# A change to a kernel

A Trainium2 kernel in raw Bass. Each change is traced through the code before it is run; then its result is given, and at the end why.

## The inputs

From the reference program:

~~~python
D_MODEL = 1024
BATCH = 1
SEQ = 256
DEPTH = 1
RET_HEADS = 4
RET_DK = 128
RET_DV = 256
RET_CHUNK = 128
ROPE_BASE = 10000.0
ATT_PATTERNS = ((128, 1), (512, 4), (2048, 16))
ATT_GROUPS = 3
ATT_HEADS_PER_GROUP = 4
ATT_HEADS = ATT_GROUPS * ATT_HEADS_PER_GROUP
ATT_DH = 128
ATT_QBLOCK = 128
REL_BUCKETS = 32
REL_MAX_EXACT = REL_BUCKETS // 2
REL_MAX_DIST = 2048
N_EXPERTS = 32
TOP_K = 4
D_EXPERT = D_MODEL
SWIGLU_LIMIT = 7.0
SWIGLU_ALPHA = 1.702
MOE_BLOCK = 128
EPS = 1e-6
GN_EPS = 1e-5
RET_QK_W = RET_HEADS * RET_DK
RET_V_W = RET_HEADS * RET_DV
ATT_W = ATT_HEADS * ATT_DH
ATT_OUT_W = ATT_HEADS_PER_GROUP * ATT_DH
IN_SPLITS = (RET_QK_W, RET_QK_W, RET_V_W, RET_V_W, ATT_W, ATT_W, ATT_W, D_MODEL, D_MODEL)
IN_W = 9728
DEPTH_2 = 2
N_MIXERS = 2
HEAD_DIM = 64
N_MIX_HEADS = 12
W_MIX = N_MIX_HEADS * HEAD_DIM
N_MEM_HEADS = 4
W_MEM = N_MEM_HEADS * HEAD_DIM
N_MEM = 256
GMLP_CHUNK = 128
MOBA_BLOCK = 256
MOBA_TOPK = 3
MOBA_Q_BLOCK = 64
LN_EPS = 1e-5
def setup_inputs(seed=0):
    out = dict(first_inputs(seed))
    for name, value in second_inputs(seed + 1).items():
        if name != "x":
            out[name + "_2"] = value
    return out
def setup_inputs(seed=0):
    import zlib
    import numpy as np
    out = dict(_drawn_inputs(seed))
    spreads = {}
    factors = {'g_mix': 4.208,
     'rel_bias': 5.609,
     'g_ffn': 3.565,
     'b_router': 5.51,
     'b_mlp1': 8.0,
     'b_mlp2': 45.157,
     'g_final': 2.715,
     'a_ln_v_g_2': 89.906,
     'a_ln_v_b_2': 91.574,
     'a_b_s_2': 8.948,
     'mem_2': 2.758,
     'w_mem_kv_2': 2.694}
    for name, (base, spread) in spreads.items():
        noise = np.random.default_rng([zlib.crc32(name.encode()), seed]).standard_normal(out[name].shape)
        drawn = base * np.exp(spread * noise) if base else spread * noise
        out[name] = __import__('jax').numpy.asarray(drawn.astype(out[name].dtype))
    for name, factor in factors.items():
        out[name] = (out[name] * factor).astype(out[name].dtype)
    return out
~~~

## The kernel

This version passes the check below. Parts that the changes do not touch are left out, as marked.

~~~python
import math
from contextlib import ExitStack
import numpy as np
import concourse.bass as bass
from concourse import mybir
FP32 = mybir.dt.float32
F32R = mybir.dt.float32r
I32 = mybir.dt.int32
ALU = mybir.AluOpType
ACT = mybir.ActivationFunctionType
AX = mybir.AxisListType
P = 128
S = 256
T = S // P
D = 1024
KC = D // P
N = 512
# ... lines 18 to 28 left out
HEADS, DH = 12, 64
# ... lines 30 to 34 left out
SLOT = 2048
RING = 12
BANKS = 8
WIDE = 256
UNIT = SLOT // 2
BUFFERS = 4
# ... lines 41 to 70 left out
    half = RDK // 2
# ... lines 72 to 90 left out
class Job:
    def __init__(self, name, by, slots, units):
        self.name, self.by, self.slots, self.units = name, by, slots, units
        self.index = self.bank = self.freed = self.before = self.hi = None
        self.apart = False
class Jobs:
    def __init__(self, banks):
        self.banks, self.turn = list(banks), 0
        self.list, self.by_name, self.counts, self.last_in = [], {}, {"act": 0, "dve": 0}, {}
        self.jobs = self.highs = self.parts = self.taken = 0
        self.slots, self.units, self.released, self.raw_released = [], [], {}, {}
        self.takes = {}
    def _slot(self, kind, src):
# ... lines 104 to 108 left out
        parts = 2 if kind == "wide" else -(-k * n // UNIT)
        new = list(range(len(self.units), len(self.units) + parts))
        for part in range(parts):
# ... lines 112 to 115 left out
    def rows(self, w, col, n=N):
        per = SLOT // n
# ... lines 118 to 121 left out
    def raw(self, src):
        return [self._slot("raw", src)]
    def add(self, name, by, slots=(), bank=None, high=False):
        job = Job(name, by, list(slots), [u for q in slots for u in self.slots[q][2]])
        job.index = self.jobs
        self.jobs += 1
        if bank is None:
            bank = self.banks[self.turn % len(self.banks)]
            self.turn += 1
        job.bank, job.before = bank, self.last_in.get(bank)
        self.last_in[bank] = job
        self.counts[by] += 1
        job.freed = self.counts[by]
        if high:
            self.highs += 1
            job.hi = self.highs
        self.list.append(job)
        self.by_name[name] = job
        self._release(job)
        return job
# ... lines 142 to 150 stand in the diff
        self.raw_released[slots[-1]] = ("taken", self.taken)
    def _release(self, job):
        for u in job.units[:-1]:
            if u not in self.released:
                self.parts += 1
                self.released[u] = ("part", self.parts)
        if job.units:
            self.released[job.units[-1]] = ("full", job.index + 1)
        for q in job.slots:
            if self.slots[q][0] == "raw":
                if q == job.slots[-1]:
                    self.raw_released[q] = ("full", job.index + 1)
# ... lines 163 to 165 left out
    def full(self, name):
        return self.by_name[name].index + 1
    def sequence(self):
        passed = 0
        head = [n for n, job in enumerate(self.list) if 0 in job.units][0]
        def split(u):
            yield "split", u
            for job in self.takes.get(u, ()):
                yield "take", job
        raw = [n for n, job in enumerate(self.list[:head]) if job.slots]
        start = raw[-1] if raw else head - 1
        for n, job in enumerate(self.list):
# ... lines 178 to 184 stand in the diff
                shared = len(job.units) - BUFFERS
                if job.name[-1] == "0":
                    before = job.units[:shared]
                else:
                    before, after = job.units[shared:-1], job.units[-1:]
            for part in (before, after):
                for u in part:
                    if u == passed:
                        passed += 1
                        if u + BUFFERS < len(self.units):
                            yield from split(u + BUFFERS)
                if part is before and job.index is not None:
                    yield "job", job
class Stream:
    def __init__(self, nc, sem, jobs, ring, ring_slots, high, low):
        self.nc, self.jobs, self.ring, self.ring_slots, self.high, self.low = nc, jobs, ring, ring_slots, high, low
        self.full, self.part, self.taken = sem("full"), sem("part_done"), sem("slot_taken")
        self.freed = {"act": sem("freed_by_act"), "dve": sem("freed_by_dve")}
        self.slot_here = [sem(f"slot_here{k}") for k in range(ring_slots)]
        self.hi_ready, self.lo_ready = sem("hi_ready"), sem("lo_ready")
    def wait_tensor(self, eng, release):
        which, n = release
        eng.wait_ge({"full": self.full, "part": self.part, "taken": self.taken}[which], n)
    def wait_freed(self, eng, name):
        job = self.jobs.by_name[name]
        eng.wait_ge(self.freed[job.by], job.freed)
    def wait_here(self, eng, q):
        eng.wait_ge(self.slot_here[q % self.ring_slots], 16 * (q // self.ring_slots + 1))
    def load(self, sp, q):
        kind, src, _ = self.jobs.slots[q]
        if q >= self.ring_slots:
            old = q - self.ring_slots
            if self.jobs.slots[old][0] == "raw":
                self.wait_tensor(sp, self.jobs.raw_released[old])
            else:
                sp.wait_ge(self.lo_ready, self.jobs.slots[old][2][-1] + 1)
        k, n = src.shape[1], src.shape[2]
        at = (q % self.ring_slots) * SLOT
        sp.dma_start(self.ring[:, at:at + k * n].rearrange("p (k n) -> p k n", n=n), src).then_inc(self.slot_here[q % self.ring_slots], 16)
    def views(self, u):
        q, part, chunks, n = self.jobs.units[u]
        at = (q % self.ring_slots) * SLOT
        if self.jobs.slots[q][0] == "wide":
            raw = self.ring[:, at:at + SLOT].rearrange("p (k n) -> p k n", k=KC)[:, :, P * part:P * part + P]
            return raw, *(b[:, u % BUFFERS, :].rearrange("p (k n) -> p k n", k=KC) for b in (self.high, self.low))
        raw = self.ring[:, at + UNIT * part:at + UNIT * part + chunks * n]
        return raw, self.high[:, u % BUFFERS, 0:chunks * n], self.low[:, u % BUFFERS, 0:chunks * n]
    def split_high(self, act, u):
        raw, hi, _ = self.views(u)
        self.wait_here(act, self.jobs.units[u][0])
        if u >= BUFFERS:
            self.wait_tensor(act, self.jobs.released[u - BUFFERS])
        self.nc.scalar.copy(hi, raw).then_inc(self.hi_ready, 1)
    def split_low(self, dve, u):
        raw, hi, lo = self.views(u)
        dve.wait_ge(self.hi_ready, u + 1)
        self.nc.vector.tensor_tensor(lo, raw, hi.bitcast(FP32), ALU.subtract).then_inc(self.lo_ready, 1)
    def start(self, pe, job):
        if job.before is not None:
            pe.wait_ge(self.freed[job.before.by], job.before.freed)
    def natural(self, pe, jobs, outs, xh, xl, ready=None):
        units = jobs[0].units
# ... lines 247 to 251 left out
        per = self.jobs.units[units[0]][2]
        for u, tiles, final in passes:
# ... lines 254 to 268 left out
            if final and u != units[-1]:
                last.then_inc(self.part, 1)
    def transposed(self, pe, job, bank, xh, xl):
        for a, u in enumerate(job.units):
# ... lines 273 to 279 left out
            last.then_inc(self.full if u == job.units[-1] else self.part, 1)
# ... lines 281 to 302 left out
def mixer(nc, M, A, scratch):
    x_sb, bank, small = M["x"], M["bank"], M["small"]
    ctx = ExitStack()
    RING_MIX = 4
    base = M["base"]
    arena = ctx.enter_context(nc.sbuf_tensor("mixer_arena", [P, 18944], FP32))
    M = dict(M, mixer=ctx.enter_context(nc.sbuf_tensor("mixer_consts", [P, TABLE_W["mixer"]], FP32)))
    ring = ctx.enter_context(nc.sbuf_tensor("mixer_ring", [P, RING_MIX * SLOT], FP32))
    high = ctx.enter_context(nc.sbuf_tensor("mixer_w_hi", [P, BUFFERS, UNIT], F32R))
    low = ctx.enter_context(nc.sbuf_tensor("mixer_w_lo", [P, BUFFERS, UNIT], F32R))
    xh = ctx.enter_context(nc.sbuf_tensor("mixer_x_hi", [P, 2 * KC, S], F32R))
    xl = ctx.enter_context(nc.sbuf_tensor("mixer_x_lo", [P, 2 * KC, S], F32R))
    rows_mod = free(base, 0, 4, D)
# ... lines 316 to 323 left out
    rv = free(arena, 4096, T, D)
    sig = free(arena, 4096, T, D)
    rg = free(arena, 6144, T, D)
    akT = free(arena, 8192, AG * AH, S)
    g_ffn_row = free(arena, 8192, D)
    nT = free(arena, 11264, KC, S)
    hT = free(arena, 0, KC, S)
    av = free(arena, 11264, T, AG * AH * ADH)
    probsT = free(arena, 14336, 2, 2 * AG, P)
    tab = arena[0:AH, 14336:14336 + AG * TAB].rearrange("p (g n) -> p g n", g=AG)
    sT = free(arena, 14336, 2, 2, P)
# ... lines 335 to 341 stand in the diff
    negmax, mx2, lsum, rsum = small[:, 80:82], free(small, 84, 2, 2), free(small, 88, 2, 2), small[:, 92:94]
    rows16, b12 = arena[0:4 * KC, 4096:4096 + P], M["b12"]
    columns = free(small, 96, 3 * KC)
    g_col, shift_b, scale_b = columns[:, 0:KC], columns[:, KC:2 * KC], columns[:, 2 * KC:3 * KC]
    shift, scale, scale_1 = (free(small, 120 + KC * n, KC) for n in range(3))
# ... lines 347 to 354 stand in the diff
            g, j = ada_left.pop(0)
            ada_piece(g, j)
            if j == 3:
                jobs.add(f"ada{g}", "dve", bank=BANKS - 1)
    jobs.add("cT", "act")
    for g in range(AG):
        jobs.add(f"tab{g}", "act")
    for t in range(T):
        for half in range(2):
# ... lines 364 to 372 stand in the diff
    for n in range(2):
        for t in range(T):
            jobs.add(f"rT{n}{t}", "act")
# ... lines 376 to 378 left out
    units = [(h, t) for h in range(RH) for t in range(T)]
# ... lines 380 to 383 left out
    for what, col in (("aq", 3072), ("ak", 4608)):
# ... lines 385 to 399 left out
    for u in range(len(units) + 1):
# ... lines 401 to 408 left out
        if filler:
            for _ in range(2 if u == 1 else 1):
                name, by, w, col = filler.pop(0)
                jobs.pair(name, by, jobs.rows(w, col))
            if u == 1:
                jobs.add("ao0", "dve", high=True)
        elif u == len(units) - 1:
            for n in range(4, 8):
                jobs.add(f"mod{n}", "act")
        some_ada()
    assert not filler and not ada_left
    for half in range(2):
        jobs.pair(f"to{half}", "dve", jobs.rows(A["w_att_o"][0], N * half))
    for n in range(8, 12):
        jobs.add(f"mod{n}", "dve" if n in (8, 9) else "act")
    for t in range(T):
        for half in range(2):
            jobs.add(f"mT{t}{half}", "dve", high=True)
    for half in range(2):
        jobs.pair(f"wo{half}", "dve", jobs.rows(A["w_o"][0], N * half))
    with ctx:
        def sem(name):
            return ctx.enter_context(nc.semaphore("mix_" + name))
        stream = Stream(nc, sem, jobs, ring, RING_MIX, high, low)
        full, freed_by_act, freed_by_dve = stream.full, stream.freed["act"], stream.freed["dve"]
        wait_freed, xh_ready, ga_applied = stream.wait_freed, sem("xh_ready"), sem("ga_applied")
        const_here, table_here, x_here, tiny_here, rel_here = sem("const_here"), sem("table_here"), sem("x_here"), sem("tiny_here"), sem("rel_here")
        columns_ready, hx_high, hx_low, scale_ready, h_value = sem("columns_ready"), sem("hx_high"), sem("hx_low"), sem("scale_ready"), sem("h_value")
# ... lines 437 to 444 left out
        def high_places(job, b, parts=None):
            parts = xh if parts is None else parts
# ... lines 447 to 454 left out
        def _(sp):
            sp.dma_start(rows16[0:KC, :], A["c"][0].rearrange("(k p) -> k p", p=P)).then_inc(tiny_here, 16)
            sp.dma_start(rows16[KC:2 * KC, :], A["g_mix"][0].rearrange("(k p) -> k p", p=P)).then_inc(tiny_here, 16)
            sp.dma_start(rows16[2 * KC:4 * KC, :], A["b_ada"][0, 0:2 * D].rearrange("(k p) -> k p", p=P)).then_inc(tiny_here, 16)
            sp.dma_start(M["common"][:, :], A["table_common"]).then_inc(const_here, 16)
            sp.dma_start(x_sb[:, :, :], A["x"][0].rearrange("(t p) d -> p t d", p=P)).then_inc(x_here, 16)
            for q in range(len(jobs.slots)):
                stream.load(sp, q)
                if q == 8:
                    sp.dma_start(M["mixer"][:, :], A["table_mixer"]).then_inc(table_here, 16)
                    sp.dma_start(M["b12"][:, :], A["b_ada"][0].rearrange("(k n) -> k n", n=N)).then_inc(table_here, 16)
        @block.gpsimd
        def _(pool):
# ... lines 468 to 473 left out
            pool.wait_ge(hx_low, KC)
# ... lines 475 to 478 left out
            pool.dma_start(g_ffn_row.unsqueeze(1), A["g_ffn"][0:1, :].partition_broadcast(P)).then_inc(ffn_row_here, 16)
            pool.wait_ge(ffn_row_here, 16)
        @block.scalar
        def _(act):
# ... lines 483 to 488 left out
            for what, job in jobs.sequence():
                if what == "split":
                    stream.split_high(act, job)
# ... lines 492 to 496 left out
                if job.hi:
                    act.wait_ge(full, job.index + 1)
                    dst, src = high_places(job, b)
# ... lines 500 to 510 stand in the diff
                        nc.scalar.activation(M["var8"], M["var8"], ACT.Sqrt).then_inc(ret_root_ready, 1)
                    continue
                if name == "tab0":
# ... lines 514 to 517 left out
                if name == "cT":
                    nc.scalar.copy(columns, b[:, KC:4 * KC]).then_inc(columns_ready, 1)
                    last = nc.scalar.activation(cs, b[:, 0:KC], ACT.Silu)
                elif name.startswith("nT"):
                    t, half = int(name[2]), int(name[3])
                    last = nc.scalar.copy(nT[:, 4 * half:4 * half + 4, P * t:P * t + P], b.rearrange("p (k s) -> p k s", k=4))
                elif name.startswith("tab"):
                    last = nc.scalar.copy(tab[:, int(name[3:]), :], b[0:AH, 0:TAB])
                elif name.startswith("mod"):
                    n = int(name[3:])
                    dst = rows_mod[:, {4: 0, 6: 1, 10: 3}[n - n % 2], N * (n % 2):N * (n % 2) + N]
                    last = nc.scalar.copy(dst, b)
                elif name.startswith("rv"):
                    n, t = int(name[2]), int(name[4])
                    last = nc.scalar.copy(rv[:, t, N * n:N * n + N], b)
                elif name.startswith("rT"):
                    n, t = int(name[2]), int(name[3])
                    last = nc.scalar.copy(qkT[:, n, :, P * t:P * t + P], b.rearrange("p (h s) -> p h s", h=RH))
                elif name.startswith("rg"):
# ... lines 537 to 541 left out
                elif name.startswith("ak"):
                    n = int(name[2:])
                    last = nc.scalar.copy(akT[:, 2 * n:2 * n + 2, :], b.rearrange("p (a s) -> p a s", a=2))
# ... lines 545 to 555 left out
                elif name[:2] in ("sa", "sb"):
                    u = int(name[2:])
                    h, t = units[u]
                    w, part = P * (t + 1), "ab".index(name[1])
# ... lines 560 to 569 left out
        def _(dve):
            step = Chain(dve, dve_step)
            wait_freed(dve, "cT")
            dve.wait_ge(squares_ready, T)
            nc.vector.tensor_scalar(rstd, sumsq, 1.0 / D, EPS, ALU.mult, ALU.add).then_inc(mean_ready, 1)
# ... lines 575 to 577 left out
            for t in range(T):
                nc.vector.tensor_scalar(hnat[:, t, :], x_sb[:, t, :], rstd[:, t:t + 1], None, ALU.mult).then_inc(h_ready, 1)
            dve.wait_ge(columns_ready, 1)
            step.mark(nc.vector.tensor_scalar(scale_1, scale_b, 1.0, None, ALU.add))
            wait_freed(dve, "cT")
            cos, sin = const(M, "cos", T, 64), const(M, "sin", T, 64)
            decay = const(M, "decay", 2, RH, P)
            def divide(u):
# ... lines 586 to 590 left out
                nc.vector.tensor_scalar(pr, pr, rsum[:, u % 2:u % 2 + 1], None, ALU.mult).then_inc(probs_ready, 1)
            def take(job):
                g, j = int(job.name[3]), int(job.name[5])
                at = (job.slots[0] % RING_MIX) * SLOT
                stream.wait_here(dve, job.slots[0])
                for k in range(2):
                    rows, c = ring[:, at + D * k:at + D * k + D], cs[:, 2 * j + k:2 * j + k + 1]
                    if j + k == 0:
                        if g > 2:
                            dve.wait_ge(full, jobs.full(f"ada{g - 1}"))
                        step(nc.vector.tensor_scalar(ada_sums[g], rows, c, None, ALU.mult))
                        continue
                    if k == 0:
                        dve.wait_ge(stream.taken, job.freed - 1)
# ... lines 605 to 607 left out
                    else:
                        ins.then_inc(stream.taken, 1)
            for what, job in jobs.sequence():
# ... lines 611 to 618 left out
                if job.hi:
                    dve.wait_ge(full, job.index + 1)
                    dve.wait_ge(xh_ready, job.hi)
                    dst, src = high_places(job, b, xl)
                    nc.vector.tensor_tensor(dst, src, high_places(job, b)[0].bitcast(FP32), ALU.subtract).then_inc(freed_by_dve, 1)
# ... lines 624 to 626 left out
                if job.by != "dve":
                    if name[:2] == "ga":
                        half, t = int(name[2]), int(name[4])
                        cols = slice(N * half, N * half + N)
                        wait_freed(dve, f"ro{half}t{t}")
                        wait_freed(dve, name)
                        nc.vector.tensor_tensor(m1[:, t, cols], m1[:, t, cols], sig[:, t, cols], ALU.mult).then_inc(ga_applied, 1)
                    if name[:2] == "sb":
                        u = int(name[2:])
                        w = P * (units[u][1] + 1)
                        ba = bank[jobs.by_name[f"sa{u}"].bank].rearrange("p (g k) -> p g k", k=S)[:, :, 0:w]
                        dve.wait_ge(full, jobs.full(name))
                        step.mark(nc.vector.tensor_reduce(mx2[:, u % 2, 0:1], ba, AX.XY, ALU.max))
                        step(nc.vector.tensor_reduce(mx2[:, u % 2, 1:2], b[:, 0:w], AX.X, ALU.max))
                        nc.vector.tensor_reduce(negmax[:, u % 2:u % 2 + 1], mx2[:, u % 2, :], AX.X, ALU.max, negate=True).then_inc(max_ready, 1)
                        if u < 2:
                            divide(u)
# ... lines 644 to 652 stand in the diff
                    step.sync()
                    nc.vector.tensor_tensor(scale_1, b[:, 0:KC], scale_1, ALU.add).then_inc(freed_by_dve, 1)
# ... lines 655 to 673 stand in the diff
                    dve.wait_ge(full, job.index + 1)
                    half = N * (n % 2)
                    dve.wait_ge(ffn_row_here, 16)
                    dst, row = rows_mod[:, 2, :], g_ffn_row
                    nc.vector.scalar_tensor_tensor(dst[:, half:half + N], b, 1.0, row[:, half:half + N], ALU.add, ALU.mult).then_inc(freed_by_dve, 1)
                    continue
                if name[:2] in ("rq", "rk"):
                    i, t = "qk".index(name[1]), int(name[3])
                    dve.wait_ge(full, job.index + 1)
                    if T * i + t:
                        dve.wait_ge(rot_ready, T * i + t)
                    else:
# ... lines 686 to 688 left out
                    c1 = cos[:, t, :].unsqueeze(1).to_broadcast([P, RH, 64])
                    s1 = sin[:, t, :].unsqueeze(1).to_broadcast([P, RH, 64])
                    lo, hi = rot[:, t, i, :, 0:64], rot[:, t, i, :, 64:128]
                    step.mark(nc.vector.tensor_tensor(lo, v[:, :, 0:64], c1, ALU.mult))
                    step.mark(nc.vector.tensor_tensor(hi, v[:, :, 0:64], s1, ALU.mult))
                    step.mark(nc.vector.tensor_tensor(rtmp[:, 0], v[:, :, 64:128], s1, ALU.mult))
                    nc.vector.tensor_tensor(rtmp[:, 1], v[:, :, 64:128], c1, ALU.mult).then_inc(freed_by_dve, 1)
                    step.sync()
                    dve.wait_ge(freed_by_dve, job.freed)
# ... lines 698 to 700 left out
                if name.startswith("rs"):
# ... lines 702 to 705 left out
                    nc.vector.tensor_tensor(sT[:, u % 2, 0:t + 1, :], src, decay[:, 0:t + 1, h, :], ALU.mult).then_inc(freed_by_dve, 1)
                    continue
                if name.startswith("ry"):
# ... lines 709 to 714 left out
                    nc.vector.tensor_copy(ynat[:, t, RDV * h:RDV * h + RDV], b[:, 0:RDV]).then_inc(freed_by_dve, 1)
                    if u == 7:
                        step.sync()
                        dve.wait_ge(freed_by_dve, job.freed)
# ... lines 719 to 722 left out
                        for v, (h, t) in enumerate(units):
                            y = ynat[:, t, RDV * h:RDV * h + RDV]
                            step.mark(nc.vector.tensor_scalar(y, y, M["mv8"][:, v, 0:1], M["var8"][:, v:v + 1], ALU.subtract, ALU.mult))
                        step.sync()
                        for t in range(T):
                            nc.vector.tensor_tensor(rg[:, t, :], rg[:, t, :], ynat[:, t, :], ALU.mult).then_inc(ret_ready, 1)
                    continue
                half, t = int(name[2]), int(name[4])
                cols = slice(N * half, N * half + N)
                dve.wait_ge(full, job.index + 1)
                if name.startswith("to"):
                    wait_freed(dve, f"gb{half}t{t}")
                    nc.vector.tensor_tensor(sig[:, t, cols], sig[:, t, cols], b, ALU.mult).then_inc(freed_by_dve, 1)
                    dve.wait_ge(freed_by_dve, job.freed)
                    dve.wait_ge(ga_applied, 2 * T)
                    nc.vector.tensor_tensor(m1[:, t, cols], m1[:, t, cols], sig[:, t, cols], ALU.add).then_inc(merged_ready, 1)
                elif name.startswith("wo"):
                    wait_freed(dve, "mod5")
                    dve.wait_ge(merged_ready, 2 * T)
                    nc.vector.tensor_tensor(sig[:, t, cols], b, rows_mod[:, 0, cols], ALU.mult).then_inc(freed_by_dve, 1)
                    dve.wait_ge(freed_by_dve, job.freed)
                    nc.vector.tensor_tensor(x_sb[:, t, cols], x_sb[:, t, cols], sig[:, t, cols], ALU.add).then_inc(x_ready, 1)
            dve.wait_ge(x_ready, 2 * T)
        @block.tensor
        def _(pe):
            ones, anti = const(M, "ones"), const(M, "anti")
            pe.wait_ge(const_here, 16)
            pe.wait_ge(tiny_here, 48)
            def bias_of(b, n, width):
                pick = ident[0:12, n:n + 1].to_broadcast([12, width])
                return nc.tensor.matmul(b, pick, b12[:, :], start=False, stop=True)
# ... lines 754 to 759 stand in the diff
                    continue
                stream.start(pe, job)
                if name == "cT":
                    last = nc.tensor.transpose(b[:, 0:4 * KC], rows16[:, :], ident[0:4 * KC, 0:4 * KC])
                elif name.startswith("tab"):
                    g = int(name[3:])
                    if g == 0:
                        pe.wait_ge(rel_ready, 1)
                        pe.wait_ge(rel_here, 32)
# ... lines 769 to 791 stand in the diff
                        pe.wait_ge(h_ready, t + 1)
                    else:
                        pe.wait_ge(merged_ready, 2 * T)
                    src = hnat if name[0] == "n" else m1
                    for k in range(4):
                        last = nc.tensor.transpose(b[:, P * k:P * k + P], src[:, t, N * half + P * k:N * half + P * k + P], ident)
                elif name.startswith("rT"):
                    i, t = int(name[2]), int(name[3])
                    pe.wait_ge(rot_ready, T * i + t + 1)
                    for h in range(RH):
                        last = nc.tensor.transpose(b[:, P * h:P * h + P], rot[:, t, i, h, :], ident)
# ... lines 803 to 851 left out
                else:
# ... lines 853 to 856 left out
                    if name == "rqt0":
                        ready = lambda n: pe.wait_ge(hx_low, 2 * n + 2)
# ... lines 859 to 867 left out
def experts(nc, M, A):
    x_sb, psum, bank, small = M["x"], M["psum"], M["bank"], M["small"]
    ctx = ExitStack()
    ring = ctx.enter_context(nc.sbuf_tensor("expert_ring", [P, RING * SLOT], FP32))
    arena = ctx.enter_context(nc.sbuf_tensor("expert_arena", [P, 10752], FP32))
# ... lines 873 to 894 left out
    rows_mod = free(M["base"], 0, 4, D)
    sumsq, rstd = small[:, 0:2], small[:, 2:4]
    top, gate4, first = free(small, 8, T, 8), free(small, 24, T, 4), free(small, 32, T, 8)
# ... lines 898 to 900 left out
    ident, ones, before = const(M, "ident"), const(M, "ones"), const(M, "before")
# ... lines 902 to 907 left out
    jobs = Jobs(range(BANKS))
    for t in range(T):
        for half in range(2):
# ... lines 911 to 916 left out
    with ctx:
        def sem(name):
            return ctx.enter_context(nc.semaphore("moe_" + name))
        full, freed_by_act, freed_by_dve = sem("full"), sem("freed_by_act"), sem("freed_by_dve")
# ... lines 921 to 933 left out
        def wait_freed(eng, name):
            job = jobs.by_name[name]
            eng.wait_ge(freed[job.by], job.freed)
# ... lines 937 to 944 left out
        def _(sp):
            def up_load(i, e, k, free_first):
# ... lines 947 to 949 left out
                sp.dma_start(ring[:, WIDE_SLOT * k:WIDE_SLOT * (k + 1)], src).then_inc(up_here[k], 16)
            def down_load(i, e, k, free_first):
# ... lines 952 to 954 left out
                sp.dma_start(ring[:, WIDE_SLOT * (UP + k):WIDE_SLOT * (UP + k + 1)], src).then_inc(down_here[k], 16)
# ... lines 956 to 958 left out
            for h in range(2):
                for part in range(2):
                    r = CAP * h + E * part
                    sp.dma_start(bias_raw[r:r + E, 0:D], A["b_mlp1"][0, :, D * h:D * h + D]).then_inc(bias_here, 16)
                    sp.dma_start(bias_raw[r:r + E, D:D + N], A["b_mlp2"][0, :, N * h:N * h + N]).then_inc(bias_here, 16)
# ... lines 964 to 981 left out
        def _(act):
# ... lines 983 to 986 left out
            for t in range(T):
                act.wait_ge(full, jobs.full(f"hT{t}1"))
                nc.scalar.copy(actT[:, 4:8, P * t:P * t + P], bank[jobs.by_name[f"hT{t}1"].bank].rearrange("p (k s) -> p k s", k=4)).then_inc(freed_by_act, 1)
# ... lines 990 to 993 left out
            nc.scalar.copy(bias[:, :], bias_raw).then_inc(high_ready, 1)
            def gather_out(pairs, part):
                act.wait_ge(gathered, pairs * 2 + part + 1)
                nc.scalar.copy(xg[:, 4 * part:4 * part + 4], bank[BG].rearrange("p (k j s) -> p k j s", k=4, j=2)).then_inc(xg_ready, 1)
# ... lines 998 to 1000 left out
            def y_out(i):
                act.wait_ge(down_used, (i + 1) * DOWN)
                nc.scalar.copy(y_sb, bank[BY]).then_inc(y_ready, 1)
            def aT_out(i):
                act.wait_ge(aT_full, i + 1)
                nc.scalar.copy(aT, bank[BA].rearrange("p (k s) -> p k s", k=4)).then_inc(aT_ready, 1)
# ... lines 1007 to 1030 left out
        def _(dve):
# ... lines 1032 to 1034 left out
            nc.vector.tensor_scalar(rstd, sumsq, 1.0 / D, EPS, ALU.mult, ALU.add).then_inc(mean_ready, 1)
            dve.wait_ge(root_ready, 1)
            step(nc.vector.reciprocal(rstd, rstd))
            for t in range(T):
                step(nc.vector.scalar_tensor_tensor(hn[:, t, :], x_sb[:, t, :], rstd[:, t:t + 1], rows_mod[:, 2, :], ALU.mult, ALU.mult))
                nc.vector.tensor_tensor(hn[:, t, :], hn[:, t, :], rows_mod[:, 1, :], ALU.add).then_inc(h_ready, 1)
            for t in range(T):
                dve.wait_ge(full, jobs.full(f"hT{t}0"))
                nc.vector.tensor_copy(actT[:, 0:4, P * t:P * t + P], bank[jobs.by_name[f"hT{t}0"].bank].rearrange("p (k s) -> p k s", k=4)).then_inc(freed_by_dve, 1)
            dve.wait_ge(row_here, 48)
            for t in range(T):
                dve.wait_ge(full, jobs.full(f"lg{t}"))
                nc.vector.tensor_tensor(logits[:, t, :], bank[jobs.by_name[f"lg{t}"].bank][:, 0:E], br, ALU.add).then_inc(freed_by_dve, 1)
# ... lines 1048 to 1135 left out
            def start(name):
                job = jobs.by_name[name]
                if job.before is not None:
                    pe.wait_ge(freed[job.before.by], job.before.freed)
                return bank[job.bank]
# ... lines 1141 to 1261 left out
def layer(nc, M, A, i, out=None):
    x_sb, bank, small = M["x"], M["bank"], M["small"]
    ctx = ExitStack()
    RING_LAYER = 4
    QK = W_MIX // P
    CAT, HID, MEM = KC, KC, 2 * KC
    arena = ctx.enter_context(nc.sbuf_tensor(f"layer{i}_arena", [P, 9728], FP32))
    ring = ctx.enter_context(nc.sbuf_tensor(f"layer{i}_ring", [P, RING_LAYER * SLOT], FP32))
    high = ctx.enter_context(nc.sbuf_tensor(f"layer{i}_w_hi", [P, BUFFERS, UNIT], F32R))
    low = ctx.enter_context(nc.sbuf_tensor(f"layer{i}_w_lo", [P, BUFFERS, UNIT], F32R))
    xh = ctx.enter_context(nc.sbuf_tensor(f"layer{i}_x_hi", [P, HID + FC2, S], F32R))
    xl = ctx.enter_context(nc.sbuf_tensor(f"layer{i}_x_lo", [P, HID + FC2, S], F32R))
# ... lines 1274 to 1288 left out
    ident, upto, causal = const(M, "ident"), const(M, "upto"), const(M, "causal")
    jobs = Jobs(range(BANKS))
    w_kv, w_in = A["w_mem_kv_2"], A["b_w_in_2" if i else "a_w_in_2"][0]
    units = [("mem", 0, t) for t in range(T)]
    if i:
        units += [("self", c, t) for c in range(3) for t in range(T)]
    def scores(u):
        by = "act" if units[u][0] == "mem" else "dve"
# ... lines 1297 to 1307 left out
        jobs.banks = list(range(BANKS // 2, BANKS))
# ... lines 1309 to 1312 left out
        jobs.banks, jobs.turn = list(range(BANKS)), 0
# ... lines 1314 to 1333 left out
    else:
# ... lines 1335 to 1337 left out
        def some():
            if fill:
                name, col = fill.pop(0)
# ... lines 1341 to 1356 left out
    for half in range(2):
# ... lines 1358 to 1363 left out
    for half in range(2):
        jobs.pair(f"fo{half}", "dve", jobs.rows(A["w_ffn_out_2"][i], N * half), apart=half == 1)
    with ctx:
        def sem(name):
            return ctx.enter_context(nc.semaphore(f"layer{i}_{name}"))
        stream = Stream(nc, sem, jobs, ring, RING_LAYER, high, low)
        full, freed_by_act, freed_by_dve, wait_freed = stream.full, stream.freed["act"], stream.freed["dve"], stream.wait_freed
# ... lines 1371 to 1416 left out
        def _(act):
# ... lines 1418 to 1428 left out
            for what, job in jobs.sequence():
# ... lines 1430 to 1436 left out
                if job.hi:
                    act.wait_ge(full, job.index + 1)
                    dst, src = two_parts(job, b, xh)
# ... lines 1440 to 1446 left out
                if name[:2] in ("sa", "sb"):
                    u, part = int(name[2:]), "ab".index(name[1])
# ... lines 1449 to 1451 left out
                    for n in range(2):
                        at = 2 * part + n
                        dst = probs[:, u % 2, at, 0:w]
# ... lines 1455 to 1468 left out
                if name[:2] in ("vn", "un"):
                    n, t = int(name[2]), int(name[4])
                    w = W_MIX - N if n else N
                    dst = v_nat if name[0] == "v" else u_nat
# ... lines 1473 to 1498 left out
        def _(dve):
            step = Chain(dve, step_sem)
            roots = [0]
            def take_sums():
                for t in range(T):
                    for half in range(2):
                        cols = slice(N * half, N * half + N)
# ... lines 1506 to 1539 left out
            for what, job in jobs.sequence():
# ... lines 1541 to 1551 left out
                if job.hi:
                    dve.wait_ge(full, job.index + 1)
                    dve.wait_ge(xh_ready, job.hi)
                    dst, src = two_parts(job, b, xl)
# ... lines 1556 to 1564 left out
                if name[:2] in ("sa", "sb"):
                    u, part = int(name[2:]), "ab".index(name[1])
# ... lines 1567 to 1592 left out
                elif name.startswith("sv"):
# ... lines 1594 to 1596 left out
                    for j in range(4):
                        g = 4 * n + j
                        cols = u_nat[:, :, DH * g:DH * g + DH]
                        last = nc.vector.scalar_tensor_tensor(cols, b.rearrange("p (g c d) -> p g c d", g=4, c=T)[:, j], bsT[:, g:g + 1], cols, ALU.add, ALU.mult)
                    last.then_inc(freed_by_dve, 1)
                elif name[:2] in ("pr", "fo"):
                    half, t = int(name[2]), int(name[4])
                    cols = x_sb[:, t, N * half:N * half + N]
# ... lines 1605 to 1622 left out
        def _(pe):
# ... lines 1624 to 1627 left out
            for job in jobs.list:
# ... lines 1629 to 1672 left out
                elif name[:2] in ("sa", "sb"):
                    u, part = int(name[2:]), "ab".index(name[1])
# ... lines 1675 to 1729 left out
def program(nc, A, out):
    scratch = nc.dram_tensor("bias_by_distance", (AG * AH, TAB), FP32, kind="Internal").ap()
    with ExitStack() as ctx:
        def sb(name, shape, dt=FP32):
            return ctx.enter_context(nc.sbuf_tensor(name, shape, dt))
        psum = ctx.enter_context(nc.psum_tensor("psum", [P, BANKS * N], FP32))
        M = {
# ... lines 1737 to 1742 left out
            "b12": sb("b12", [12, N]),
# ... lines 1744 to 1759 left out
    arrays, A = {}, {}
# ... lines 1761 to 1764 left out
        A[name] = nc.dram_tensor(f"in_{name}_dram", a.shape, _mybir.dt.from_np(a.dtype), kind="ExternalInput").ap()
# ... lines 1766 to 1769 left out
~~~

## The check

Each version is built for the chip and then run in the instruction-level simulator with its race detector on. The run must end, and the outputs must be finite and agree with the reference within bounds. A version can fail by a data race, a semaphore race, a deadlock, NaN or inf, wrong values, a read of memory that it has not written, or a refusal by the build. The simulator fills memory that was never written with NaN and refuses most reads of bytes that still belong to an earlier tile.

## Change 1, to the kernel above

~~~diff
--- before.py
+++ after.py
@@ -142,9 +142,13 @@
     def pair(self, name, by, slots, apart=False):
         for t in range(T):
             self.add(f"{name}t{t}", by, slots).apart = apart
-    def piece(self, name, slots):
-        job = Job(name, None, list(slots), [])
+    def piece(self, name, by, slots):
+        job = Job(name, by, list(slots), [])
         self.list.append(job)
+        if by == "pe":
+            self.parts += 1
+            self.raw_released[slots[-1]] = ("part", self.parts)
+            return
         self.takes.setdefault(len(self.units) - 1, []).append(job)
         self.taken += 1
         job.freed = self.taken
@@ -178,7 +182,10 @@
             if n == start + 1:
                 for job_taken in self.takes.get(-1, ()):
                     yield "take", job_taken
-                for u in range(min(BUFFERS, len(self.units))):
+                for u in range(2):
+                    yield from split(u)
+            if n == head:
+                for u in range(2, BUFFERS):
                     yield from split(u)
             before, after = job.units, []
             if job.apart:
@@ -335,7 +342,7 @@
     rtmp = free(arena, 14848, 2, RH, 64)
     hankel = free(arena, 15872, AG, AH, S)
     ada_sums = [free(arena, 8192, D), free(arena, 9216, D)] + [free(base, 3072, D)] * 4
-    mod4 = ctx.enter_context(nc.sbuf_tensor("mixer_mod", [P, 2, N], FP32))[:, :, :]
+    mod4 = ctx.enter_context(nc.sbuf_tensor("mixer_mod", [P, 4, D // 4], FP32))[:, :, :]
     sumsq, rstd = small[:, 0:2], small[:, 2:4]
     cs, bias_rel = small[:, 8:16], small[0:BUCKETS + 1, 16:28]
     stats, mv = free(small, 32, RH, 6), free(small, 64, RH, 2)
@@ -347,8 +354,11 @@
     ident = const(M, "ident")
     jobs = Jobs(range(BANKS - 1))
     w_in = A["w_in"][0]
-    def ada_piece(g, j):
-        jobs.piece(f"ada{g}.{j}", jobs.raw(A["w_ada"][0, 2 * P * j:2 * P * (j + 1), D * g:D * (g + 1)].rearrange("(k p) n -> p k n", p=P)))
+    ada_last = {}
+    def ada_piece(g, j, by="dve"):
+        if by == "dve":
+            ada_last[g] = jobs.taken + 1
+        jobs.piece(f"ada{g}.{j}", by, jobs.raw(A["w_ada"][0, 2 * P * j:2 * P * (j + 1), D * g:D * (g + 1)].rearrange("(k p) n -> p k n", p=P)))
     ada_left = [(g, j) for g in range(2, 6) for j in range(4)]
     def some_ada():
         if ada_left:
@@ -364,9 +374,13 @@
             jobs.add(f"nT{t}{half}", "act")
     for g in (1, 0):
         for j in range(4):
-            ada_piece(g, j)
-    for g in (1, 0):
-        jobs.add(f"col{g}", "dve")
+            ada_piece(g, j, "pe" if j == 1 + g else "dve")
+    for name in ("col1", "col0a", "col0b"):
+        jobs.add(name, "dve")
+    def column(g, k):
+        job = jobs.by_name["col1" if g else "col0a" if k < 4 else "col0b"]
+        n = k if g else k % 4
+        return job, bank[job.bank][:, n:n + 1]
     for name, col in (("rq", 0), ("rk", 512), ("rv0", 1024), ("rv1", 1536)):
         jobs.pair(name, "dve" if name in ("rq", "rk") else "act", jobs.rows(w_in, col))
         some_ada()
@@ -500,11 +514,11 @@
                     nc.scalar.copy(dst, src).then_inc(xh_ready, 1)
                     continue
                 if job.by != "act":
-                    if name == "col0":
+                    if name in ("col0a", "col0b"):
                         act.wait_ge(freed_by_act, jobs.by_name["nT11"].freed)
                         act.wait_ge(scale_ready, 1)
-                        wait_freed(act, "col0")
-                        for k in range(KC):
+                        wait_freed(act, name)
+                        for k in range(4) if name == "col0a" else range(4, KC):
                             nc.scalar.activation(xh[:, k, :], nT[:, k, :], ACT.Identity, bias=shift[:, k:k + 1], scale=scale[:, k:k + 1]).then_inc(hx_high, 1)
                     if name == "ry7":
                         act.wait_ge(var_ready, 1)
@@ -644,9 +658,7 @@
                     continue
                 if name.startswith("ada"):
                     dve.wait_ge(full, job.index + 1)
-                    g = int(name[3:])
-                    r = slice(2 * 32 * (g % 2), 2 * 32 * (g % 2) + 2 * 32)
-                    nc.vector.tensor_copy(mod4[r, g // 2 - 1, :], b[r, :]).then_inc(freed_by_dve, 1)
+                    nc.vector.tensor_copy(mod4[:, int(name[3:]) - 2, :], b[:, 0:D // 4]).then_inc(freed_by_dve, 1)
                     continue
                 if name == "col1":
                     dve.wait_ge(full, job.index + 1)
@@ -655,19 +667,21 @@
                     dve.wait_ge(freed_by_dve, job.freed)
                     nc.vector.tensor_tensor(scale, scale_1, g_col, ALU.mult).then_inc(scale_ready, 1)
                     continue
-                if name == "col0":
+                if name in ("col0a", "col0b"):
                     dve.wait_ge(full, job.index + 1)
-                    nc.vector.tensor_tensor(shift, b[:, 0:KC], shift_b, ALU.add).then_inc(freed_by_dve, 1)
+                    part = range(4) if name == "col0a" else range(4, KC)
+                    nc.vector.tensor_tensor(shift[:, part[0]:part[0] + 4], b[:, 0:4], shift_b[:, part[0]:part[0] + 4], ALU.add).then_inc(freed_by_dve, 1)
                     dve.wait_ge(scale_ready, 1)
                     dve.wait_ge(freed_by_dve, job.freed)
                     wait_freed(dve, "nT11")
-                    for k in range(KC + 1):
-                        if k < KC:
+                    for k in [*part, None]:
+                        if k is not None:
                             nc.vector.tensor_scalar(hT[:, k, :], nT[:, k, :], scale[:, k:k + 1], shift[:, k:k + 1], ALU.mult, ALU.add).then_inc(h_value, 1)
-                        if k:
-                            dve.wait_ge(h_value, k)
-                            dve.wait_ge(hx_high, k)
-                            nc.vector.tensor_tensor(xl[:, k - 1, :], hT[:, k - 1, :], xh[:, k - 1, :].bitcast(FP32), ALU.subtract).then_inc(hx_low, 1)
+                        low = part[-1] if k is None else k - 1
+                        if low >= part[0]:
+                            dve.wait_ge(h_value, low + 1)
+                            dve.wait_ge(hx_high, low + 1)
+                            nc.vector.tensor_tensor(xl[:, low, :], hT[:, low, :], xh[:, low, :].bitcast(FP32), ALU.subtract).then_inc(hx_low, 1)
                     continue
                 if name.startswith("mod"):
                     n = int(name[3:])
@@ -754,6 +768,19 @@
             for job in jobs.list:
                 name = job.name
                 if job.index is None:
+                    if job.by == "pe":
+                        g, j = int(name[3]), int(name[5])
+                        stream.wait_here(pe, job.slots[0])
+                        at = (job.slots[0] % RING_MIX) * SLOT
+                        wait_freed(pe, "cT")
+                        for k in range(KC):
+                            col, out = column(g, k)
+                            first = k in ((0,) if g else (0, 4))
+                            if first:
+                                stream.start(pe, col)
+                            for a in range(2):
+                                last = nc.tensor.matmul(out, ring[:, at + D * a + P * k:at + D * a + P * k + P], cs[:, 2 * j + a:2 * j + a + 1], start=first and a == 0, stop=False)
+                        last.then_inc(stream.part, 1)
                     continue
                 b = bank[job.bank]
                 if len(job.units) and name[-2:] == "t1":
@@ -769,23 +796,27 @@
                     last = nc.tensor.matmul(b[0:AH, 0:TAB], bias_rel[:, AH * g:AH * g + AH], onehot[:, g, :], start=True, stop=True)
                 elif name.startswith("ada"):
                     g = int(name[3:])
-                    pe.wait_ge(stream.taken, 4 * (g + 1))
+                    pe.wait_ge(stream.taken, ada_last[g])
                     if g == 2:
                         pe.wait_ge(table_here, 32)
-                    for n in range(2):
-                        r = 32 * (2 * (g % 2) + n)
-                        nc.tensor.matmul(b[r:r + 32, :], ones[:, 0:32], ada_sums[g][:, N * n:N * n + N], start=True, stop=False)
-                        last = bias_of(b[r:r + 32, :], 2 * g + n, 32)
+                    for i in range(4):
+                        out = b[32 * i:32 * i + 32, 0:D // 4]
+                        nc.tensor.matmul(out, ones[:, 0:32], ada_sums[g][:, D // 4 * i:D // 4 * (i + 1)], start=True, stop=False)
+                    for i in range(4):
+                        out = b[32 * i:32 * i + 32, 0:D // 4]
+                        row = 2 * g + i // 2
+                        last = nc.tensor.matmul(out, ident[0:12, row:row + 1].to_broadcast([12, 32]), b12[:, D // 4 * (i % 2):D // 4 * (i % 2 + 1)], start=False, stop=True)
                 elif name.startswith("mod"):
                     n = int(name[3:])
                     wait_freed(pe, f"ada{n // 2}")
-                    r = 32 * (n % 4)
-                    last = nc.tensor.matmul(b, ones[r:r + 1, :], mod4[r:r + 1, n // 8, :], start=True, stop=True)
+                    for i in range(2):
+                        r = 32 * (2 * (n % 2) + i)
+                        last = nc.tensor.matmul(b[:, D // 4 * i:D // 4 * (i + 1)], ones[r:r + 1, :], mod4[r:r + 1, n // 2 - 2, :], start=True, stop=True)
                 elif name.startswith("col"):
                     g = int(name[3])
-                    pe.wait_ge(stream.taken, 4 * (2 - g))
-                    for k in range(KC):
-                        last = nc.tensor.matmul(b[:, k:k + 1], ada_sums[g][:, P * k:P * k + P], ones[:, 0:1], start=True, stop=True)
+                    pe.wait_ge(stream.taken, ada_last[g])
+                    for k in {"col1": range(KC), "col0a": range(4), "col0b": range(4, KC)}[name]:
+                        last = nc.tensor.matmul(column(g, k)[1], ada_sums[g][:, P * k:P * k + P], ones[:, 0:1], start=False, stop=k == KC - 1 or (g == 0 and k == 3))
                 elif name.startswith("nT") or name.startswith("mT"):
                     t, half = int(name[2]), int(name[3])
                     if name[0] == "n":
~~~

### Trace

1. Hunks in order.
 - `piece` takes `by`. A "pe" piece gets `raw_released = ("part", n)` and is kept out of `takes` and `taken`.
 - `sequence` splits units 0 and 1 after the raw pieces, and units 2 and 3 at `head`.
 - `mod4` goes from [P, 2, 512] to [P, 4, 256].
 - `ada_piece` records `ada_last[g]`.
 - Pieces 1.2 and 0.1 go to the tensor engine. `col0` becomes `col0a` and `col0b`, and `column` maps (g, k) to a PSUM column.
 - ScalarE runs its xh activations in two halves.
 - VectorE copies `ada` as 128 x 256 and computes shift, hT and xl in two halves.
 - PE gains the piece branch, quarter-wise `ada`, two-matmul `mod`, and `col` with `start=False`.

2. Counts. The order is 1.0, 1.1, 1.2(pe), 1.3, 0.0, 0.1(pe), 0.2, 0.3. `taken` is 1, 2, -, 3, 4, -, 5, 6. `ada_last[g] = jobs.taken + 1` is evaluated before `piece` increments, so `ada_last[1]`=3 and `ada_last[0]`=6. The later pieces of g=2 take 7 to 10, and `ada_last[2]`=10. `pe.wait_ge(stream.taken, ada_last[g])` therefore matches the last VectorE take of each g. In `take`, piece 0.2 waits `job.freed - 1` = 4, which is piece 0.0, the previous write of the same sums. j=0 stays on VectorE for both g, so the sums are always initialised. Lines 605 to 607 are left out, but their form depends on k, not on which j is skipped.

3. Ring releases. Pieces use slots q=0..7 in a ring of 4. Load 4 waits taken 1, load 5 taken 2, load 6 part 1, load 7 taken 3, load 8 taken 4, load 9 part 2, load 10 taken 5, load 11 taken 6. Does `part` count in PE order? The two pieces are listed before any job with units, so they own values 1 and 2, and `last.then_inc(stream.part, 1)` issues in list order. The Trainium skill's TensorE page states that matmuls start and complete in program order, so the increment on the last matmul covers the earlier reads of the slot. PE waits `wait_here` for q=2 (sem 2 >= 16) and q=5 (sem 1 >= 32). Neither slot can be reloaded before its part.

4. Can this cycle? Piece 1.2 waits slot 2, cT freed, and `stream.start(pe, col1)`. Banks 0..6 rotate: cT 0, tabs 1, 2, 3, nT 4, 5, 6, 0, col1 1, col0a 2, col0b 3. The banks' previous users are tab0, tab1 and tab2, freed by ScalarE ahead of its splits in `sequence`. Printed waits for the tabs are `rel_ready` and `rel_here`, and nT needs `h_ready`, set by VectorE before its sequence loop. The printed SP loop issues none of the rel transfers; their issuer is left out. SP then proceeds to load 8, where ScalarE's split of units 0 and 1 waits. No cycle shows.

5. `sequence` on both engines. `raw[-1]` is piece 0.3, so `start + 1` is col1: six takes, splits 0 and 1, then col1, col0a, col0b. At rqt0 (`head`) come splits 2 and 3 and take 2.0, since `len(self.units) - 1` = 3 after rq. ScalarE and VectorE share this generator. Slot 9 needs part 2, which PE reaches before the cols. Where there are no raw slots, `start + 1 == head`, and the old order 0..3 results.

6. PSUM accumulation in the columns. Piece 1.2: k=0, a=0 has `start=True`, which clears the bank's bits and writes column 0. a=1 adds to it. k=1..7 find clear bits, overwrite at a=0, and add at a=1. `col1` with `start=False` adds the VectorE sums. For g=0, `first` holds at k=0 (col0a's bank) and k=4 (col0b's bank), columns `k % 4`. This is the idiom named by the skill's PSUM page: only the first matmul in a bank has the flag, and the columns are disjoint. The values match `take`: ring offset `D * a + P * k` against `cs[:, 2 * j + a]`. Operands are FP32 in SBUF, outputs [128, 1]. cs is written by the cT activation, and PE waits for its release. Closed.

7. VectorE halves. col0a: k runs 0, 1, 2, 3, None; `low` is -1 (skipped), 0, 1, 2, 3, with waits 1 to 4. col0b: k=4 gives low 3 < 4, skipped; then 4..7 with waits 5 to 8. `hx_high` is produced by ScalarE after `wait_freed` of the same half, and VectorE's shift add increments freed before it waits there. Shift columns 4..7 are written only after VectorE's wait for `hx_high` 4, so after ScalarE's reads of 0..3, and the bytes are disjoint. Does the local name `low` hide the weight tensor? The printed VectorE code reaches that tensor only through `stream`, built outside. `hx_low` still reaches 8 for the pool, and rqt0 waits `2 * n + 2` in ascending order.

8. `ada`. For i=0..3, output b[32i:32i+32, 0:256] with `start=True`; then four bias matmuls with `start=False`. Does a later start clear an earlier quarter's bits? The zero region is bank x written quadrants, per the PSUM page, and each i is its own quadrant, so the bias adds. Row `2 * g + i // 2`, columns `256 * (i % 2)` of b12 give b_ada[1024g + 256i ...]. Copying all 128 rows to `mod4[:, g - 2, :]` covers g=2..5 as 0..3. Bytes per partition are unchanged: 2*512 = 4*256. Take g waits for full of ada g-1, whose `last` is behind all the reads.

9. `mod`. n=4: r=0 and 32, slice 0; n=5: r=64 and 96; n=11: r=64 and 96, slice 3. Quarters 2*(n%2)+i land at columns 256i: values right. The second `start=True` clears bits only; the first half's data stay. However, the two K=1 matmuls use row tiles 0 and 32 (or 64 and 96), write the same bank across all quadrants, and have no wait between them. The PSUM page warns that writes from different row tiles into one bank may collide when concurrent. So a hazard on silicon exists. Whether it is reported depends on whether the simulator models overlapping row tiles or keeps one PE queue in order; the printed text does not settle that. Under in-order PE execution the columns are disjoint and the result is correct.

10. Bank rotation shifts by one after the third col job. Every reuse goes through `job.before`, taken from the list, and cross-reads look up `by_name[...].bank`. No printed line assumes a number except bank 7 for ada.

11. Forecast. Counts, slots, accumulation and values close. The riskiest new PE-to-PSUM access among the columns is closed by `start=first and a == 0` with `stream.start(pe, col)`. The one remaining exposure is the pair of row tiles in `mod`, possible as a bank conflict but not certain to be reported. A pass is the likelier outcome.

Verdict before the run: it passes the check (chance of passing: 63 in 100).

### Result

The version failed with a data race.

~~~text
PsumBankConflict: PSUM bank conflict (core 0): PE WRITE(psum) and the earlier PE WRITE(psum) both use PSUM bank 5, partitions 0-31, and nothing orders them: the earlier instruction is PE instruction #1561 and engine PE is only synchronized with PE instructions through #1551. PSUM collision: two Tensor Engine matmuls from different row tiles (stationary operands at SBUF partitions 0 and 32, tiling mode 32x128) write the same PSUM bank quadrant (partitions 0-127 and 0-127) without ordering. The PE array runs different row tiles of one tiling mode concurrently; on trn2 this is NRT error 1004 (PSUM_COLLISION) at 4 or more fp32 columns per matmul and silently wrong sums at 1-2 columns.
Prior Instruction I-3284 :  PE Matmult wait:S[mix_freed_by_dve]>=8 out=[dt.float32@psum_set+2560:[[4096, 128], [1, 256]]] in=[dt.float32@mixer_mod_set:[[1024, 1], [1, 256]], dt.float32@common_consts_set+128:[[256, 1], [1, 128]]] start_tensor_calc=True stop_tensor_calc=True tile_size=(32, 128) tile_position=(0, 0) 
Current Instruction I-3285 :  PE Matmult out=[dt.float32@psum_set+2816:[[4096, 128], [1, 256]]] in=[dt.float32@mixer_mod_set+32768:[[1024, 1], [1, 256]], dt.float32@common_consts_set+8320:[[256, 1], [1, 128]]] start_tensor_calc=True stop_tensor_calc=True tile_size=(32, 128) tile_position=(32, 0)  update:S[mix_full]++1
~~~

## Trying a fix

Step 9 found it. I-3284 and I-3285 are the two matmuls of `mod4`: `mod4[r:r + 1, ...]` at partitions 0 and 32 gives row tiles (0, 0) and (32, 0), and psum offsets 2560 and 2816 share bank 5. Both halves need one row tile.

~~~diff
--- before.py
+++ after.py
@@ -812,5 +812,5 @@
                     for i in range(2):
                         r = 32 * (2 * (n % 2) + i)
-                        last = nc.tensor.matmul(b[:, D // 4 * i:D // 4 * (i + 1)], ones[r:r + 1, :], mod4[r:r + 1, n // 2 - 2, :], start=True, stop=True)
+                        last = nc.tensor.matmul(b[:, D // 4 * i:D // 4 * (i + 1)], ident[:, r:r + 1].to_broadcast([P, P]), mod4[:, n // 2 - 2, :], start=True, stop=True)
                 elif name.startswith("col"):
                     g = int(name[3])
~~~

Column `r` of `ident`, broadcast to 128 columns, selects row `r` with all 128 partitions as contraction, so both halves use the whole array and no row tiles differ. The `ada` copy writes all 128 rows of that `mod4` slice, and its release is awaited, so zeros meet only finite values. No count or space changes. The remaining risk is a later fault in the rearranged pieces or left-out lines; a pass is likely. Chance of passing: 88 in 100.

The patched version passed the check.

The run confirms the cause and the patch, though the patched version was not run on a chip. The patch cures the fault: both matmuls now span all 128 partitions, so no two row tiles meet in the bank, and no wait is added. The quarter layout of `mod4` and the rest of the change stay. It gives up only the one-row contraction: `ident` now selects row `r` out of 128. The try's "Both halves need one row tile" is too strict: a wait between the two matmuls would also order them. The printed code shows no other place to mend.

## Why change 1 failed

The rule is on the PSUM page of the Trainium skill: different row tiles may not access one bank at the same time, and software must order them. Disjoint columns do not help.

Before the change, each `mod` job was one matmul of a single row into its whole bank, and `job.before` with `start` ordered each reuse.

A chip would be harmed: that page gives error 1004 at 4 or more fp32 columns, and these matmuls have 256.

The trace in hindsight. Step 9 found the exact pair, then discounted it: "the printed text does not settle that. Under in-order PE execution the columns are disjoint and the result is correct." It assumed that in-order issue might protect the writes.

The PSUM page reports such pairs in one bank × quadrant as measured collisions and leaves their ordering to software. The code showed two row tiles on one `b` with no wait between, on every schedule. Step 11 called the conflict only "possible", although the pair was certain to be unordered, and the page's warning outweighs its general line that PSUM writes land in issue order.

Step 8 tested quadrants and flags but not row tiles: its K=12 bias matmuls follow K=128 ones in the same bank. The patched version keeps those lines and passed the check.

To carry over. Where two matmuls of one tiling mode read their operands at start partitions in different row tiles, check that they do not write the same PSUM bank quadrant without a wait between; disjoint columns and program order do not protect them.
